# A change to a kernel

A Trainium2 kernel in Tile. Each change is traced through the code before it is run; then its result is given, and at the end why.

## The inputs

From the reference program:

~~~python
D_MODEL = 1024
BATCH = 1
SEQ = 1024
DEPTH = 2
HEAD_DIM = 64
BLOCK = 128
WINDOW = 128
GRID_W = 64
A_HEADS = 6
A_KV_HEADS = 2
B_HEADS = 6
B_KV_HEADS = 2
C_HEADS = 6
C_V_DIM = 2 * HEAD_DIM
X_HEADS = 4
MEM_LEN = 256
REL_HEADS = 6
REL_BUCKETS = 32
REL_MAX_DIST = 128
ROPE_THETA = 10000.0
EPS = 1e-6
NEG_INF = -1e30
N_EVEN = (DEPTH + 1) // 2
N_ODD = DEPTH // 2
EVEN_MIX = (A_HEADS + B_HEADS + X_HEADS) * HEAD_DIM
ODD_MIX = C_HEADS * C_V_DIM + X_HEADS * HEAD_DIM
EVEN_SPLITS = (A_HEADS * HEAD_DIM, A_KV_HEADS * HEAD_DIM, A_KV_HEADS * HEAD_DIM,
               B_HEADS * HEAD_DIM, B_KV_HEADS * HEAD_DIM, B_KV_HEADS * HEAD_DIM,
               X_HEADS * HEAD_DIM, EVEN_MIX)
ODD_SPLITS = (C_HEADS * HEAD_DIM, C_HEADS * HEAD_DIM, C_HEADS * HEAD_DIM, C_HEADS * HEAD_DIM,
              C_HEADS * C_V_DIM, X_HEADS * HEAD_DIM, ODD_MIX)
EVEN_IN = sum(EVEN_SPLITS)
ODD_IN = sum(ODD_SPLITS)
kernel_name = "hybrid_window_axial_diff_encoder"
def setup_inputs(seed: int = 0) -> dict:
    key = jax.random.key(seed)
    ks = jax.random.split(key, 21)
    f32 = jnp.float32
    nrm = lambda k, shape, s: jax.random.normal(k, shape, f32) * s
    gain = lambda k, shape: 1.0 + 0.02 * jax.random.normal(k, shape, f32)
    dinv = D_MODEL ** -0.5
    return {
        "x": nrm(ks[0], (BATCH, SEQ, D_MODEL), 1.0),
        "mem": nrm(ks[1], (BATCH, MEM_LEN, D_MODEL), 1.0),
        "rel_bias": nrm(ks[2], (REL_BUCKETS, REL_HEADS), 0.5),
        "mem_norm": gain(ks[3], (D_MODEL,)),
        "final_norm": gain(ks[4], (D_MODEL,)),
        "even_norm": gain(ks[5], (N_EVEN, D_MODEL)),
        "even_w_in": nrm(ks[6], (N_EVEN, D_MODEL, EVEN_IN), dinv),
        "even_sink": nrm(ks[7], (N_EVEN, A_HEADS), 1.0),
        "even_q_norm": gain(ks[8], (N_EVEN, HEAD_DIM)),
        "even_k_norm": gain(ks[9], (N_EVEN, HEAD_DIM)),
        "even_w_mem_kv": nrm(ks[10], (N_EVEN, D_MODEL, 2 * X_HEADS * HEAD_DIM), dinv),
        "even_w_out": nrm(ks[11], (N_EVEN, EVEN_MIX, D_MODEL), EVEN_MIX ** -0.5),
        "odd_norm": gain(ks[12], (N_ODD, D_MODEL)),
        "odd_w_in": nrm(ks[13], (N_ODD, D_MODEL, ODD_IN), dinv),
        "odd_lambda_q1": nrm(ks[14], (N_ODD, HEAD_DIM), 0.1),
        "odd_lambda_k1": nrm(ks[15], (N_ODD, HEAD_DIM), 0.1),
        "odd_lambda_q2": nrm(ks[16], (N_ODD, HEAD_DIM), 0.1),
        "odd_lambda_k2": nrm(ks[17], (N_ODD, HEAD_DIM), 0.1),
        "odd_subln": gain(ks[18], (N_ODD, C_V_DIM)),
        "odd_w_mem_kv": nrm(ks[19], (N_ODD, D_MODEL, 2 * X_HEADS * HEAD_DIM), dinv),
        "odd_w_out": nrm(ks[20], (N_ODD, ODD_MIX, D_MODEL), ODD_MIX ** -0.5),
    }
def setup_inputs(seed=0):
    import zlib
    import numpy as np
    out = dict(_drawn_inputs(seed))
    spreads = {}
    factors = {'mem_norm': 8.0,
     'final_norm': 23.778,
     'even_norm': 8.0,
     'even_sink': 8.0,
     'even_q_norm': 8.0,
     'even_k_norm': 8.0,
     'odd_norm': 4.071,
     'odd_lambda_q1': 200.0,
     'odd_subln': 200.0}
    for name, (base, spread) in spreads.items():
        noise = np.random.default_rng([zlib.crc32(name.encode()), seed]).standard_normal(out[name].shape)
        drawn = base * np.exp(spread * noise) if base else spread * noise
        out[name] = __import__('jax').numpy.asarray(drawn.astype(out[name].dtype))
    for name, factor in factors.items():
        out[name] = (out[name] * factor).astype(out[name].dtype)
    return out
~~~

## The kernel

This version passes the check below. Parts that the changes do not touch are left out, as marked.

~~~python
import math
from collections import deque
from contextlib import ExitStack, nullcontext
import numpy as np
import concourse.bass as bass
import concourse.tile as tile
from concourse import mybir
from concourse.masks import make_identity
from concourse._compat import with_exitstack
F32 = mybir.dt.float32
F32R = mybir.dt.float32r
AF = mybir.ActivationFunctionType
ALU = mybir.AluOpType
AX = mybir.AxisListType
P = 128
S = 1024
D = 1024
KT = 8
TT = 8
MEM = 256
EPS = 1e-6
BIG = 3.0e38
# ... lines 23 to 28 stand in the diff
    + [("xq%d" % p, [(1280 + p * P, P)]) for p in range(2)] + [("g%d" % m, [(1536 + m * P, P)]) for m in range(8)],
    [("q%d" % h, [(64 * h, 64), (384 + 64 * h, 64)]) for h in range(6)]
    + [("k%d" % h, [(768 + 64 * h, 64), (1152 + 64 * h, 64)]) for h in range(6)]
    + [("v%d" % h, [(1536 + h * P, P)]) for h in range(6)]
# ... lines 33 to 40 stand in the diff
        self.load = load
        self.done = set()
        self.loaded = {}
        self.cur = None
        self.step = -1
    def _load(self, i):
        if i < len(self.jobs) and i not in self.loaded:
            self.loaded[i] = self.load(self.jobs[i])
# ... lines 49 to 73 left out
        for _ in range(n):
            if not self._advance():
                return
    def ensure(self, *tags):
        for t in tags:
            while t not in self.done:
                if not self._advance():
                    if t in self.done:
                        break
                    raise RuntimeError("job %s is held back at step %d" % (t, self.step))
# ... lines 84 to 88 left out
def encoder_kernel(ctx, tc, A):
    nc = tc.nc
    PSUM = bass.MemoryType.PSUM
    DRAM = bass.MemoryType.DRAM
    def pool(stack, name, side="left", space=None):
# ... lines 94 to 96 left out
    const = pool(ctx, "const")
    wp = pool(ctx, "wp")
    sm = pool(ctx, "sm")
    ps = pool(ctx, "ps", space=PSUM)
    dr = pool(ctx, "dr", space=DRAM)
    def dma(out, in_, eng=None):
        if out.dtype == F32R and in_.dtype == F32R:
            out, in_ = out.bitcast(F32), in_.bitcast(F32)
        (eng or nc.sync).dma_start(out=out, in_=in_)
    ident = const.tile([P, P], F32, name="ident")
# ... lines 107 to 116 stand in the diff
    w_in = [A["w_in0"], A["w_in1"]]
    w_mem = [A["w_mem0"], A["w_mem1"]]
# ... lines 119 to 124 stand in the diff
    def ps_s(name):
        return ps.tile([P, 1024], F32, tag="S", name=name, bufs=2)
    def ps_t(name):
# ... lines 128 to 134 stand in the diff
    def load_w(src, fast=False, after=None):
        his, los = [], []
        for kh in range(2):
            raw = wp.tile([P, 4, P], F32, tag="wr", name="wr", bufs=2)
            dma(raw, src[:, 4 * kh:4 * kh + 4, :])
            hi = wp.tile([P, 4, P], F32R, tag="wh", name="wh", bufs=4)
            lo = wp.tile([P, 4, P], F32R, tag="wl", name="wl", bufs=4)
            with (tc.issue_after(after) if after is not None else nullcontext()):
                nc.vector.tensor_copy(hi, raw)
                (nc.vector if fast else nc.gpsimd).tensor_tensor(out=lo, in0=raw, in1=hi, op=ALU.subtract)
            his.append(hi)
            los.append(lo)
# ... lines 147 to 159 stand in the diff
        pend = []
        for c0 in range(0, ntok, 512):
            n = min(512, ntok - c0)
            acc = ps_a("acc")[:, :n]
            i = 0
# ... lines 165 to 171 stand in the diff
                            pend.extend(consume(c0, n, acc))
                        elif pend:
                            pend.pop(0)()
                        yield
        while pend:
            pend.pop(0)()
            yield
    def split_to(hi, lo, src, scale=None):
        if scale is None:
            nc.scalar.copy(hi, src)
            return nc.vector.tensor_tensor(out=lo, in0=src, in1=hi, op=ALU.subtract)
        else:
            nc.scalar.activation(hi, src, AF.Identity, scale=scale)
            return nc.vector.scalar_tensor_tensor(out=lo, in0=src, scalar=scale, in1=hi,
                                           op0=ALU.mult, op1=ALU.subtract)
    def norm_tile(xt, junk):
        ss = stat("ss")
        nc.scalar.activation(junk, xt, AF.Square, accum_out=ss)
        v = stat("v")
        nc.vector.tensor_scalar(out=v, in0=ss, scalar1=1.0 / D, scalar2=EPS, op0=ALU.mult, op1=ALU.add)
        r = stat("r")
        rstd_from(r, v, 1)
        return r
    def scale_tile(xt, r):
        nc.vector.tensor_scalar(out=xt, in0=xt, scalar1=r, scalar2=None, op0=ALU.mult)
    def transpose_tile(xt, hT, t):
        hh, hl = hT
        for j in range(2):
            T = ps_t("tx")
# ... lines 201 to 205 left out
            split_to(hh[:, 4 * j:4 * j + 4, o], hl[:, 4 * j:4 * j + 4, o], Tv)
    def bcast_row(pl, row, tag, bufs=1):
        t = pl.tile([P, D], F32, tag=tag, name=tag, bufs=bufs)
        dma(t, row.partition_broadcast(P))
        return t
    class Main:
        pass
# ... lines 213 to 219 stand in the diff
        return M.pl.tile([P, 512], dt, tag="sg", name=name, bufs=M.cfg["sg"])
    def new_q(M, name):
        n, b = M.cfg["Q"]
        return M.pl.tile([P, n], F32R, tag="Q", name=name, bufs=b)
    def new_k(M, name):
        return M.pl.tile([P, 1024], F32R, tag="K", name=name, bufs=M.cfg["K"])
    def new_kl(M, name):
        return M.pl.tile([P, 1024], F32R, tag="KL", name=name, bufs=M.cfg["KL"])
    def new_v(M, name):
        return M.pl.tile([P, 8, 2, P], F32R, tag="V", name=name, bufs=M.cfg["V"])
    def q_rows(dst, dc, hi, lo, src_half, hi_half, n=512):
        s = slice(src_half * 64, src_half * 64 + 64)
        a = slice(hi_half * 64, hi_half * 64 + 64)
        b = slice(64 - hi_half * 64, 128 - hi_half * 64)
        dma(dst[a, dc:dc + n], hi[s, :n])
        dma(dst[b, dc:dc + n], lo[s, :n])
    def k_rows(dst, dc, hi, src_half, n=512):
        s = slice(src_half * 64, src_half * 64 + 64)
        dma(dst[0:64, dc:dc + n], hi[s, :n])
        dma(dst[64:128, dc:dc + n], hi[s, :n])
    def v_consume(M, c0, n, acc, put):
        raw = sg(M, "vraw", F32)[:, :n]
# ... lines 242 to 260 left out
        def c(c0, n, acc):
            nc.scalar.activation(gt[:, c0:c0 + n], acc, AF.Silu)
            return []
        return c
    def new_gate(M):
        return M.pl.tile([P, S], F32, tag="gy", name="gy", bufs=M.cfg["gy"])
    def y_evac(M, acc, gt, hr, c0, n=256):
# ... lines 268 to 273 left out
    def run_steps(steps, jobs, hooks=None):
# ... lines 275 to 307 left out
    class Step:
# ... lines 309 to 311 left out
        fill = 0
    def qk(ps_ap, qt, qc, kh, kl, kvh, ks, n):
        r = slice(kvh * 64, kvh * 64 + 64)
        nc.tensor.matmul(ps_ap, qt[:, qc:qc + P], kh[:, ks:ks + n], start=True, stop=False)
        nc.tensor.matmul(ps_ap, qt[r, qc:qc + P], kl[r, ks:ks + n], start=False, stop=True)
# ... lines 317 to 324 stand in the diff
            if st.sub == 0:
                st.grp["pt"] = new_pt(M)
            h, lo = st.grp["pt"]
            for j in range(2):
                T = ps_t("te")
# ... lines 330 to 338 left out
            def c(c0, n, acc):
                hi = sg(M)
                nc.scalar.copy(hi[:, :n], acc)
                nc.vector.tensor_tensor(out=X["kl"][:, p, :], in0=acc, in1=hi[:, :n], op=ALU.subtract)
                for h in range(2):
                    k_rows(X["kh"][:, 2 * p + h, :], 0, hi, h, n)
                return []
# ... lines 346 to 356 left out
        steps = []
        for qb in range(8):
# ... lines 359 to 416 left out
    hl = r1.tile([P, KT, S], F32R, name="hl0")
    hT = (hh, hl)
    M = open_main(right, "right", 0)
    att = ExitStack()
    M.at = pool(att, "att0", "right")
    M.ebufs = 3
    top_stack = ExitStack()
    top = pool(top_stack, "top", "right")
    cosT = top.tile([P, S], F32, name="cosT")
    sinT = top.tile([P, S], F32, name="sinT")
    small = const.tile([P, N_SMALL], F32, name="small")
# ... lines 428 to 453 stand in the diff
            last[0] = split_to(hh[:, k, c], hl[:, k, c], T, small[:, C_GE + k:C_GE + k + 1])
    last = [None]
    def job(jobs, tag, src, run, after=-1):
        jobs.append(dict(tag=tag, src=src, run=run, after=after))
    fast = [True, None]
    ld = lambda j: load_w(j["src"], fast[0], fast[1])
# ... lines 460 to 495 stand in the diff
        return consume
    Bq = [None] * 6
    B = {}
    Aq = [None] * 6
    Ak = {}
    Xq = [None] * 4
    gates = {}
    def bk_dst(c0, f):
# ... lines 504 to 524 stand in the diff
            split_to(hi, lo, acc, -0.125)
            for h in range(2):
                g = 2 * p + h
                if Qs[g] is None:
                    Qs[g] = new_q(M, "q")
                q_rows(Qs[g], c0, hi, lo, h, hi_half(g))
            return []
        return c
    def ak_consume(c0, n, acc):
# ... lines 534 to 536 left out
        hi = sg(M)
        nc.scalar.copy(hi, acc)
        nc.vector.tensor_tensor(out=Ak["kl"][:, c0:c0 + 512], in0=acc, in1=hi, op=ALU.subtract)
# ... lines 540 to 542 left out
    def v_job(store, full):
        def run(w):
            store["v"] = new_v(M, "v")
            put = (put_v_full if full else put_v_kv)(store["v"])
            yield from proj_job(w, hT, S, lambda c0, n, acc: v_consume(M, c0, n, acc, put))
        return run
    def gate_job(m):
        def run(w):
            gates[m] = new_gate(M)
            yield from proj_job(w, hT, S, gate_consume(gates[m]))
# ... lines 553 to 572 stand in the diff
    gt(0, 7)
    add(0, jl, "bk", lambda w: proj_job(w, hT, S, rope_job(1, bk_dst)))
# ... lines 575 to 602 stand in the diff
            T = ps_t("tm")
        Tk = T[:, (k % 2) * 256:(k % 2) * 256 + 256]
# ... lines 605 to 625 stand in the diff
    nc.vector.tensor_copy(vs, vp[0:6, :])
    dma(vec_d, vs)
    dma(skew_d, bass.AP(vec_d.tensor, vec_d.offset, [[512, 6], [0, P], [1, 512]]))
# ... lines 629 to 635 stand in the diff
    le = const.tile([P, 2], F32, name="le")
    nc.scalar.activation(le, ls, AF.Exp)
    nlam = const.tile([P, 1], F32, name="nlam")
    nc.vector.tensor_scalar(out=nlam, in0=le[:, 1:2], scalar1=le[:, 0:1], scalar2=-LAM_INIT,
                            op0=ALU.subtract, op1=ALU.add)
    gs = const.tile([P, 1], F32, name="gs")
    nc.vector.tensor_scalar(out=gs, in0=gsub, scalar1=1.0 - LAM_INIT, scalar2=None, op0=ALU.mult)
    jobs.ensure("m3", "g7")
    fast[0] = False
    def skew_src(h):
        return bass.AP(skew_d.tensor, skew_d.offset + h * P * 512 + 127, [[511, P], [1, 384]])
# ... lines 647 to 662 stand in the diff
                       j * 512, 512)
                mn = stat("mn")
                nc.vector.tensor_reduce(out=mn, in_=Sp, op=ALU.min, axis=AX.X)
                et = new_e(M)
                z = stat("z")
# ... lines 668 to 674 stand in the diff
            if st.sub == 1:
                def s3(h=h, qb=qb, grp=grp):
                    ph, pl_ = grp["pt"]
                    acc = ps_a("ob")[:, :256]
                    n = 0
                    for kt in range(8):
                        for pt in (ph, pl_):
                            nc.tensor.matmul(acc, B["v"][:, kt, h // 3, :], pt[:, kt, :],
                                             start=(n == 0), stop=(n == 15))
# ... lines 684 to 708 stand in the diff
            e = [None]
# ... lines 710 to 717 stand in the diff
                z = stat("z2", 2)
                for j in range(2):
                    qb = 2 * p + j
                    lo, hi = max(0, qb - 1) * P, min(8, qb + 2) * P
                    c = lo - (qb - 1) * P
                    n = hi - lo
                    qk(Sp[:, j, c:c + n], Aq[h], qb * P, Ak["k"][h // 3], Ak["kl"], h // 3, lo, n)
                    nc.vector.tensor_tensor_reduce(out=et[:, j, c:c + n], in0=Sp[:, j, c:c + n],
                                                   in1=abias[h][:, c:c + n], scale=1.0,
                                                   scalar=nsink[:, h:h + 1], op0=ALU.add, op1=ALU.min,
                                                   accum_out=mn[:, j:j + 1])
                    nc.scalar.activation(et[:, j, c:c + n], et[:, j, c:c + n], AF.Exp,
                                         bias=mn[:, j:j + 1], scale=-1.0, accum_out=z[:, j:j + 1])
                es = stat("es", 2)
                nc.scalar.activation(es, mn, AF.Exp, bias=sinkb[:, h:h + 1], scale=1.0)
                nc.vector.tensor_tensor(out=z, in0=z, in1=es, op=ALU.add)
                rz = stat("rz2", 2)
                nc.vector.reciprocal(rz, z)
                for j in range(2):
# ... lines 737 to 748 stand in the diff
                    T = ps_t("ta")
                    for r in range(r0, r1_):
                        nc.tensor.transpose(T[:, r * P:(r + 1) * P], e[0][:, j, r * P:(r + 1) * P], ident)
                    Tv = T.rearrange("p (k c) -> p k c", k=4)[:, r0:r1_, :]
                    o = slice(j * P, j * P + P)
                    split_to(ph[:, j + r0:j + r1_, o], pl_[:, j + r0:j + r1_, o], Tv)
            st.s2 = s2
            def s3(h=h, p=p, grp=grp):
                ph, pl_ = grp["pt"]
                acc = ps_a("oa")[:, :256]
                seq = [(1, 0, 256), (2, 0, 256)]
# ... lines 760 to 764 left out
                for s, c, w in seq:
                    for pt in (ph, pl_):
                        nc.tensor.matmul(acc[:, c:c + w], Ak["v"][:, 2 * p - 1 + s, h // 3, :],
                                         pt[:, s, c:c + w], start=(n == 0), stop=(n == 2 * len(seq) - 1),
                                         skip_group_check=True)
# ... lines 770 to 780 stand in the diff
        if top_stack is not None and "bq2" in jobs.done and "topped" not in abias:
            top_stack.close()
            abias["topped"] = True
        if "g2" in jobs.done:
# ... lines 785 to 791 stand in the diff
    jobs.drain()
    top_stack.close()
    att.close()
    right.close()
    def out_proj(l, hT_next, stack):
        op = pool(stack, "op%d" % l, "right" if l == 0 else "left")
        if wpool[0] is None:
            (left if l == 0 else right).close()
            wpool[0] = pool(left if l == 0 else right, "wo%d" % l, "left" if l == 0 else "right")
        gb = bcast_row(op, A["odd_norm"][0] if l == 0 else A["final_norm"], "gb")
        while len(wout) < 16:
# ... lines 803 to 862 stand in the diff
    hh1 = r2.tile([P, KT, S], F32R, name="hh1")
    hl1 = r2.tile([P, KT, S], F32R, name="hl1")
# ... lines 865 to 870 left out
    hT = (hh1, hl1)
    M = open_main(left, "left", 1)
    M.at = M.pl
    M.ebufs = 4
    jl = []
    C = [dict() for _ in range(6)]
    gates = {}
# ... lines 878 to 882 left out
            def c(c0, n, acc):
                hi = sg(M)
                nc.scalar.copy(hi, acc)
                nc.vector.tensor_tensor(out=C[h]["kl"][:, c0:c0 + 512], in0=acc, in1=hi, op=ALU.subtract)
                for m in range(2):
                    k_rows(C[h]["k"][m], c0, hi, m)
                return []
            yield from proj_job(w, hT, S, c)
        return run
    def half_q(store, p, hi_half):
        def c(c0, n, acc):
            hi, lo = sg(M), sg(M)
            split_to(hi, lo, acc, -0.125)
            for m in range(2):
                q = new_q(M, "cq")
                store[(2 * p + m, c0 // 512)] = q
                q_rows(q, 0, hi, lo, m, hi_half(m))
# ... lines 900 to 910 stand in the diff
    for p in range(2):
        add(1, jl, "xq%d" % p, lambda w, p=p: proj_job(w, hT, S, half_q(Xq1, p, lambda m: m)))
    for tag, src, run in mem_jobs(M, 1, memT, X):
        job(jl, tag, src, run)
    gt(1, 6)
    gt(1, 7)
# ... lines 917 to 923 left out
    jobs = Jobs(jl, ld)
# ... lines 925 to 933 left out
    steps = x_steps(M, X, gates, 3, lambda h, qb: (Xq1[(h, qb // 4)], (qb % 4) * P), (ysc[1][0], ysc[1][1]))
    for st in steps:
        st.need = ("xq0", "xq1", "m3")
    for h in range(6):
        for qb in range(8):
# ... lines 939 to 988 left out
                    sq = M.pl.tile([P, 256], F32, tag="sq", name="sqc", bufs=2)
# ... lines 990 to 1021 left out
            steps.append(st)
    def hooks1(i):
        if "g5" in jobs.done:
# ... lines 1025 to 1031 stand in the diff
    jobs.drain()
    left.close()
    st1 = ExitStack()
# ... lines 1035 to 1037 left out
_INS = ["x", "mem", "rel_bias", "final_norm", "odd_norm"]
def _tiled(w, pieces):
    t = np.concatenate([w[:, c:c + n] for c, n in pieces], axis=1)
    return t.reshape(8, P, P).transpose(1, 0, 2)
def _layout(inputs):
    g = {k: np.asarray(v) for k, v in inputs.items()}
# ... lines 1044 to 1058 stand in the diff
def _constants():
    inv = (1.0 / (np.float32(10000.0) ** (np.arange(0, 32, 2, dtype=np.float32) / np.float32(32)))).astype(np.float32)
    t = np.arange(S)
    row = (t // 64).astype(np.float32)
# ... lines 1063 to 1074 stand in the diff
    large = 8 + (np.log(nf / np.float32(8)) / np.float32(math.log(16.0)) * np.float32(8)).astype(np.int32)
    large = np.minimum(large, 15)
    b = np.where(rel > 0, 16, 0) + np.where(n < 8, n, large)
    onehot = (np.arange(32)[:, None] == b[None, :]).astype(np.float32)
    r = np.arange(384)[None, :] - 128 - np.arange(128)[:, None]
    mask = np.where(np.abs(r) <= 128, 0.0, 1e30).astype(np.float32)
    return dict(cosT=cosT, sinT=sinT, onehot=onehot, mask=mask)
# ... lines 1082 to 1094 left out
~~~

## The check

Each version is built for the chip and then run in the instruction-level simulator with its race detector on. The run must end, and the outputs must be finite and agree with the reference within bounds. A version can fail by a data race, a semaphore race, a deadlock, NaN or inf, wrong values, a read of memory that it has not written, or a refusal by the build. The simulator fills memory that was never written with NaN and refuses most reads of bytes that still belong to an earlier tile. Tile gives a tile its slot at its first write; tiles of one tag take their slots in the order in which the code first writes them, while other ready work may be reordered; a deadlock over slots is found when the kernel is built.

## Change 1, to the kernel above

~~~diff
--- before.py
+++ after.py
@@ -23,6 +23,7 @@
 LAM_INIT = 0.8 - 0.6 * math.exp(-0.3 * 1)
 TOEP = 1920
 XPOS = (0, 2, 1, 3)
+EARLY = (6, 7)
 TILES = (
     [("aq%d" % p, [(p * P, P)]) for p in range(3)] + [("ak", [(384, P)]), ("av", [(512, P)])]
     + [("bq%d" % p, [(640 + p * P, P)]) for p in range(3)] + [("bk", [(1024, P)]), ("bv", [(1152, P)])]
@@ -33,8 +34,21 @@
     + [("xq%d" % p, [(2304 + p * P, P)]) for p in range(2)] + [("g%d" % m, [(2560 + m * P, P)]) for m in range(8)],
 )
 TIDX = [{n: i for i, (n, _) in enumerate(t)} for t in TILES]
-KORD = ((6, 7, 3, 4, 5, 0, 1, 2), (6, 7, 0, 1, 2, 3, 4, 5))
-C_SINK, C_FAR, C_LAM, C_QN, C_KN, C_SUB, C_GE, C_GM, N_SMALL = 0, 6, 18, 274, 275, 276, 277, 285, 293
+KORD = ((6, 7, 3, 0, 4, 1, 2, 5), (6, 7, 0, 1, 2, 3, 4, 5))
+C_SINK, C_FAR, C_QN, C_KN, C_SUB, C_GE, C_GM, C_BLK, N_SMALL = 0, 6, 18, 19, 20, 21, 29, 37, 39
+ALL = np.arange(P)
+ROPE = ALL.reshape(2, 2, 2, 16).transpose(2, 1, 3, 0).reshape(P)
+class Halves:
+    def __init__(self, tiles):
+        self.tiles = tiles
+    def __getitem__(self, idx):
+        p, k, c = idx
+        if isinstance(k, slice):
+            t = k.start // 4
+            k = slice(k.start - 4 * t, k.stop - 4 * t)
+        else:
+            t, k = divmod(k, 4)
+        return self.tiles[t][p, k, c]
 class Jobs:
     def __init__(self, jobs, load):
         self.jobs = jobs
@@ -107,10 +121,6 @@
     make_identity(nc, ident)
     ones2 = const.tile([P, 2], F32, name="ones2")
     nc.vector.memset(ones2, 1.0)
-    blk2 = const.tile([P, 2], F32, name="blk2")
-    nc.vector.memset(blk2, 0.0)
-    nc.vector.memset(blk2[0:64, 0:1], 1.0)
-    nc.vector.memset(blk2[64:128, 1:2], 1.0)
     nhalf = const.tile([P, 16], F32, name="nhalf")
     nc.vector.memset(nhalf, -0.5)
     x_d, out_d = A["x"][0], A["out"][0]
@@ -119,6 +129,8 @@
     w_out = [A["w_out0"], A["w_out1"]]
     ysc = [dr.tile([8, P, S], F32, name="ysc%d" % l) for l in range(2)]
     x1sc = dr.tile([S, D], F32, name="x1sc")
+    bq_d = [dr.tile([P, S], F32R, name="bq_d%d" % h) for h in range(6)]
+    aq_d = [dr.tile([P, S], F32R, name="aq_d%d" % h) for h in range(6)]
     memT_d = [dr.tile([P, KT, MEM], F32R, name="memT%d" % i) for i in range(2)]
     vec_d = dr.tile([6, 512], F32, name="vec_d")
     skew_d = dr.tile([6, P, 512], F32, name="skew_d")
@@ -128,7 +140,7 @@
         return ps.tile([P, 512], F32, tag="T", name=name, bufs=2)
     def ps_a(name):
         return ps.tile([P, 512], F32, tag="A", name=name, bufs=2)
-    def stat(name, n=1, bufs=4):
+    def stat(name, n=1, bufs=3):
         return sm.tile([P, n], F32, tag=name, name=name, bufs=bufs)
     def rstd_from(dst, var, n):
         nc.gpsimd.tensor_tensor(out=dst, in0=var, in1=nhalf[:, :n], op=ALU.pow)
@@ -147,13 +159,17 @@
         return his, los
     def load_wout(l, i, pl):
         nh, k = divmod(i, 8)
-        raw = wp.tile([P, 512], F32, tag="wr", name="wor", bufs=2)
+        tag, bufs = (("wr", 2), ("wh", 4), ("wl", 4))[(0, 1, 2, 1, 2)[i % 5]]
+        raw = wp.tile([P, 512], F32, tag=tag, name="wor", bufs=bufs)
         dma(raw, w_out[l][KORD[l][k], :, nh * 512:(nh + 1) * 512])
         hi = pl.tile([P, 512], F32R, tag="woh", name="woh", bufs=16)
         lo = pl.tile([P, 512], F32R, tag="wol", name="wol", bufs=16)
         nc.scalar.copy(hi, raw)
-        nc.gpsimd.tensor_tensor(out=lo, in0=raw, in1=hi, op=ALU.subtract)
+        (nc.gpsimd if i % 2 else nc.vector).tensor_tensor(out=lo, in0=raw, in1=hi, op=ALU.subtract)
         return hi, lo
+    lastmm = [None]
+    def after_fill():
+        return tc.issue_after(lastmm[0].ins) if lastmm[0] is not None else nullcontext()
     def proj_job(w, hT, ntok, consume):
         hh, hl = hT
         his, los = w
@@ -165,7 +181,7 @@
             for k in range(KT):
                 wh, wl = his[k // 4][:, k % 4, :], los[k // 4][:, k % 4, :]
                 for a, b in ((wh, hh), (wh, hl), (wl, hh)):
-                    nc.tensor.matmul(acc, a, b[:, k, c0:c0 + n], start=(i == 0), stop=(i == 23))
+                    lastmm[0] = nc.tensor.matmul(acc, a, b[:, k, c0:c0 + n], start=(i == 0), stop=(i == 23))
                     i += 1
                     if i % 8 == 0:
                         if i == 24:
@@ -213,7 +229,7 @@
     def open_main(stack, side, l):
         M = Main()
         M.pl = pool(stack, "main%d" % l, side)
-        M.cfg = (dict(Q=(1024, 8), K=2, KL=1, V=2, gy=2, sg=5) if l == 0
+        M.cfg = (dict(Q=(1024, 4), K=4, KL=2, V=2, gy=4, sg=3) if l == 0
                  else dict(Q=(512, 6), K=4, KL=2, V=2, gy=2, sg=3))
         return M
     def sg(M, name="sg", dt=F32R):
@@ -317,8 +333,8 @@
     def new_e(M):
         return M.at.tile([P, 1024], F32, tag="e", name="e", bufs=M.ebufs)
     def new_pt(M):
-        h = M.at.tile([P, 8, 256], F32R, tag="PTh", name="PTh", bufs=1)
-        lo = M.at.tile([P, 8, 256], F32R, tag="PTl", name="PTl", bufs=1)
+        h, lo = (Halves([M.at.tile([P, 4, 256], F32R, tag="PT%s%d" % (c, j), name="PT" + c, bufs=1)
+                         for j in range(2)]) for c in "hl")
         return h, lo
     def dense_s2(M, e, st):
         def f():
@@ -428,26 +444,23 @@
     dma(small, A["small"])
     sinkb = small[:, C_SINK:C_SINK + 6]
     gsub = small[:, C_SUB:C_SUB + 1]
+    blk2 = small[:, C_BLK:C_BLK + 2]
     xts = []
     for t in range(TT):
-        xt = M.pl.tile([P, D], F32, tag="Q", name="xt", bufs=8)
+        xt = M.pl.tile([P, D], F32, tag=("Q", "K")[t // 4], name="xt", bufs=4)
         xts.append(xt)
     def load_x(t):
-        dma(xts[t], x_d[t * P:(t + 1) * P, :], nc.sync if t % 2 == 0 else nc.scalar)
+        dma(xts[t], x_d[t * P:(t + 1) * P, :])
     memt = M.pl.tile([P, 2, D], F32, tag="V", name="memt", bufs=2)
-    for t in range(4):
-        load_x(t)
-    for t in range(2):
-        dma(memt[:, t, :], A["mem"][0, t * P:(t + 1) * P, :], nc.scalar)
-    for t in range(4, 8):
-        load_x(t)
     def x_half(th):
         ts = range(4 * th, 4 * th + 4)
         for t in ts:
-            r = norm_tile(xts[t], ps_s("junk"))
+            r = norm_tile(xts[t], new_e(M))
             scale_tile(xts[t], r)
         for k in range(KT):
-            T = ps_t("tx")
+            if k % 3 == 0:
+                T2 = ps_s("tx2")
+            T = ps_t("tx") if k % 3 == 2 else T2[:, (k % 3) * 512:(k % 3) * 512 + 512]
             for i, t in enumerate(ts):
                 nc.tensor.transpose(T[:, i * P:(i + 1) * P], xts[t][:, k * P:(k + 1) * P], ident)
             c = slice(th * 512, th * 512 + 512)
@@ -460,36 +473,36 @@
     def rope_job(idx, dst):
         gcol = gq if idx == 0 else small[:, C_KN:C_KN + 1]
         def consume(c0, n, acc):
-            qg, sq, rot = sg(M, "qg", F32), sg(M, "sq", F32), sg(M, "rot", F32)
+            qg, rot = (top.tile([P, 512], F32, tag=n_, name=n_, bufs=1) for n_ in ("qg", "rot"))
+            sq = sg(M, "sq", F32)
+            nc.scalar.activation(sq, acc, AF.Square)
             nc.scalar.activation(qg, acc, AF.Identity, scale=gcol)
-            nc.scalar.activation(sq, acc, AF.Square)
-            for b in range(4):
-                o = b * 32
-                dma(rot[o:o + 16, :], qg[o + 16:o + 32, :])
-                dma(rot[o + 16:o + 32, :], qg[o:o + 16, :])
+            for a, b in ((slice(0, 64), slice(64, 128)), (slice(64, 128), slice(0, 64))):
+                nc.scalar.activation(rot[a, :], acc[b, :], AF.Identity, scale=gcol[b, :])
             cs = slice(c0, c0 + 512)
+            nc.gpsimd.tensor_tensor(out=qg, in0=qg, in1=cosT[:, cs], op=ALU.mult)
+            nc.gpsimd.tensor_tensor(out=rot, in0=rot, in1=sinT[:, cs], op=ALU.mult)
             st = {}
             def d1():
                 T = ps_t("ssq")
-                for i in range(4):
-                    nc.tensor.matmul(T[:, 2 * i:2 * i + 2], sq[:, i * P:(i + 1) * P], blk2,
-                                     start=True, stop=True)
+                with after_fill():
+                    for i in range(4):
+                        nc.tensor.matmul(T[:, 2 * i:2 * i + 2], sq[:, i * P:(i + 1) * P], blk2,
+                                         start=True, stop=True)
                 v = stat("v8", 8, 2)
                 nc.vector.tensor_scalar(out=v, in0=T[:, 0:8], scalar1=1.0 / 64, scalar2=EPS,
                                         op0=ALU.mult, op1=ALU.add)
                 r = stat("r8", 8, 2)
                 rstd_from(r, v, 8)
-                st["r"] = r
-                nc.gpsimd.tensor_tensor(out=qg, in0=qg, in1=cosT[:, cs], op=ALU.mult)
-                nc.gpsimd.tensor_tensor(out=rot, in0=rot, in1=sinT[:, cs], op=ALU.mult)
+                R = st["R"] = sg(M, "rr", F32)
+                nc.scalar.copy(R.rearrange("p (t d h) -> p t h d", t=4, h=2),
+                               r.rearrange("p (t h) -> p t h", h=2).unsqueeze(3).to_broadcast([P, 4, 2, 64]))
                 nc.vector.tensor_tensor(out=qg, in0=qg, in1=rot, op=ALU.add)
             def d2():
                 T = ps_t("rbc")
-                rv = st["r"].rearrange("p (t h) -> p t h", h=2)
-                nc.scalar.copy(sq.rearrange("p (t h d) -> p t h d", t=4, h=2),
-                               rv.unsqueeze(3).to_broadcast([P, 4, 2, 64]))
-                for i in range(4):
-                    nc.tensor.transpose(T[:, i * P:(i + 1) * P], sq[:, i * P:(i + 1) * P], ident)
+                with after_fill():
+                    for i in range(4):
+                        nc.tensor.transpose(T[:, i * P:(i + 1) * P], st["R"][:, i * P:(i + 1) * P], ident)
                 nc.vector.tensor_tensor(out=rot, in0=qg, in1=T, op=ALU.mult)
                 dst(c0, rot)
             return [d1, lambda: None, d2]
@@ -504,21 +517,35 @@
         if "k" not in B:
             B["k"] = [new_k(M, "bk0"), new_k(M, "bk1")]
             B["kl"] = new_kl(M, "bkl")
-        hi = sg(M)
-        nc.scalar.copy(hi, f)
-        nc.vector.tensor_tensor(out=B["kl"][:, c0:c0 + 512], in0=f, in1=hi, op=ALU.subtract)
+        hi, lo = sg(M), sg(M)
+        split_to(hi, lo, f)
+        c = slice(c0, c0 + 512)
         for h in range(2):
-            k_rows(B["k"][h], c0, hi, h)
+            dma(B["k"][h][0:64, c], hi[h::2, :])
+            dma(B["k"][h][64:128, c], hi[h::2, :])
+            dma(B["kl"][64 * h:64 * h + 64, c], lo[h::2, :])
     def bq_dst(p):
         def f_(c0, f):
             hi, lo = sg(M), sg(M)
             split_to(hi, lo, f)
+            c = slice(c0, c0 + 512)
             for h in range(2):
                 g = 2 * p + h
-                if Bq[g] is None:
-                    Bq[g] = new_q(M, "bq")
-                q_rows(Bq[g], c0, hi, lo, h, g // 3)
+                a = 64 * (g // 3)
+                dma(bq_d[g][a:a + 64, c], hi[h::2, :])
+                dma(bq_d[g][64 - a:128 - a, c], lo[h::2, :])
         return f_
+    def load_q(store, src, h):
+        store[h] = new_q(M, "q")
+        dma(store[h], src[h])
+    def aq_consume(p):
+        def c(c0, n, acc):
+            hi, lo = sg(M), sg(M)
+            split_to(hi, lo, acc, -0.125)
+            for h in range(2):
+                q_rows(aq_d[2 * p + h], c0, hi, lo, h, (2 * p + h) // 3)
+            return []
+        return c
     def q_consume(Qs, p, hi_half):
         def c(c0, n, acc):
             hi, lo = sg(M), sg(M)
@@ -553,20 +580,26 @@
         return run
     X = {}
     jl = []
-    NX, NB, NA = 8, 48, 24
+    NX = 8
+    seq = [("B", 0, qb) for qb in range(8)]
+    bs = [("B", h, qb) for h in range(1, 6) for qb in range(8)]
+    as_ = [("A", h, p) for h in range(6) for p in range(4)]
+    for i in range(4):
+        for c in "BBABBABBABBABBAA":
+            seq.append((as_ if c == "A" else bs).pop(0))
+    def last_step(kind, h):
+        return max(i for i, x in enumerate(seq) if x[:2] == (kind, h))
     def add(l, jl, tag, run, after=-1):
         job(jl, tag, w_in[l][TIDX[l][tag]], run, after)
     def aq(p, after):
-        add(0, jl, "aq%d" % p, lambda w: proj_job(w, hT, S, q_consume(Aq, p, lambda g: g // 3)), after)
+        add(0, jl, "aq%d" % p, lambda w: proj_job(w, hT, S, aq_consume(p)), after)
     def bq(p, after):
         add(0, jl, "bq%d" % p, lambda w: proj_job(w, hT, S, rope_job(0, bq_dst(p))), after)
     def gt(l, m, after=-1):
         add(l, jl, "g%d" % m, gate_job(m), after)
     for p in range(2):
         add(0, jl, "xq%d" % p, lambda w, p=p: proj_job(w, hT, S, q_consume(Xq, p, lambda g: g % 2)))
-    mem_h = M.at.tile([P, KT, MEM], F32R, tag="PTh", name="mem_h", bufs=1)
-    mem_l = M.at.tile([P, KT, MEM], F32R, tag="PTl", name="mem_l", bufs=1)
-    memT = (mem_h, mem_l)
+    memT = mem_h, mem_l = new_pt(M)
     for tag, src, run in mem_jobs(M, 0, memT, X):
         job(jl, tag, src, run)
     gt(0, 6)
@@ -575,28 +608,37 @@
     bq(0, -1)
     add(0, jl, "bv", v_job(B, False))
     bq(1, -1)
-    bq(2, NX)
-    gt(0, 3, NX + 1)
-    add(0, jl, "av", v_job(Ak, False), NX + 1)
-    gt(0, 4, NX + 1)
-    aq(0, NX + 14)
-    gt(0, 5, NX + 20)
-    aq(1, NX + 17)
-    gt(0, 0, NX + 20)
-    aq(2, NX + 33)
-    add(0, jl, "ak", lambda w: proj_job(w, hT, S, ak_consume), NX + NB)
-    gt(0, 1, NX + NB + 2)
-    gt(0, 2, NX + NB + 11)
+    bq(2, -1)
+    gt(0, 3, 1)
+    add(0, jl, "ak", lambda w: proj_job(w, hT, S, ak_consume), NX)
+    add(0, jl, "av", v_job(Ak, False), NX)
+    aq(0, NX)
+    gt(0, 0, NX)
+    aq(1, NX)
+    gt(0, 4, NX + 2)
+    gt(0, 1, NX + 4)
+    aq(2, NX)
+    gt(0, 5, NX + last_step("B", 1) + 2)
+    gt(0, 2, NX + last_step("A", 1) + 2)
     jobs = Jobs(jl, ld)
     gq = const.tile([P, 1], F32, name="gq")
     nc.vector.tensor_scalar(out=gq, in0=small[:, C_QN:C_QN + 1], scalar1=-0.125, scalar2=None, op0=ALU.mult)
     nsink = const.tile([P, 6], F32, name="nsink")
     nc.vector.tensor_scalar(out=nsink, in0=sinkb, scalar1=-1.0, scalar2=None, op0=ALU.mult)
+    for t in range(4):
+        load_x(t)
     x_half(0)
     fast[1] = last[0].ins
     jobs._load(0)
+    for t in range(4, 8):
+        load_x(t)
+    x_half(1)
+    fast[1] = None
+    jobs._load(1)
     for t in range(2):
-        r = norm_tile(memt[:, t, :], ps_s("junk"))
+        dma(memt[:, t, :], A["mem"][0, t * P:(t + 1) * P, :])
+    for t in range(2):
+        r = norm_tile(memt[:, t, :], new_e(M))
         scale_tile(memt[:, t, :], r)
     for k in range(KT):
         if k % 2 == 0:
@@ -605,21 +647,20 @@
         for t in range(2):
             nc.tensor.transpose(Tk[:, t * P:(t + 1) * P], memt[:, t, k * P:(k + 1) * P], ident)
         split_to(mem_h[:, k, :], mem_l[:, k, :], Tk, small[:, C_GM + k:C_GM + k + 1])
-    x_half(1)
-    fast[1] = None
     X["kh"] = M.at.tile([P, 4, MEM], F32R, tag="e", name="xkh", bufs=3)
-    X["kl"] = top.tile([P, 2, MEM], F32R, name="xkl")
+    X["kl"] = M.pl.tile([P, 2, MEM], F32R, tag="KL", name="xkl", bufs=2)
     X["v"] = M.pl.tile([P, 2, 4, P], F32R, tag="V", name="xv", bufs=2)
-    dma(cosT, A["cosT"], nc.gpsimd)
-    dma(sinT, A["sinT"], nc.gpsimd)
+    dma(cosT, A["cosT"])
+    dma(sinT, A["sinT"])
     jobs.ensure("xq1")
-    dma(memT_d[0], mem_h)
-    dma(memT_d[1], mem_l)
+    for i in range(2):
+        for j in range(2):
+            dma(memT_d[i][:, 4 * j:4 * j + 4, :], memT[i].tiles[j])
     tab = const.tile([32, 6], F32, name="tab")
-    dma(tab, A["rel_bias"], nc.gpsimd)
+    dma(tab, A["rel_bias"])
     nc.vector.tensor_scalar(out=tab, in0=tab, scalar1=-1.0, scalar2=None, op0=ALU.mult)
     oh = sg(M, "oh", F32)[:32, :]
-    dma(oh, A["onehot"], nc.gpsimd)
+    dma(oh, A["onehot"])
     vp = ps_t("vp")
     nc.tensor.matmul(vp[0:6, :], tab, oh, start=True, stop=True)
     vs = sg(M, "vs", F32)[:6, :]
@@ -629,7 +670,8 @@
     far = const.tile([P, 2, 6], F32, name="far")
     nc.vector.tensor_scalar(out=far, in0=small[:, C_FAR:C_FAR + 12].rearrange("p (a b) -> p a b", a=2), scalar1=-1.0, scalar2=None, op0=ALU.mult)
     lp = sg(M, "lp", F32)[:, :128].rearrange("p (a b) -> p a b", a=2)
-    lamt = small[:, C_LAM:C_LAM + 256].rearrange("p (a b) -> p a b", a=4)
+    lamt = sg(M, "lamt", F32)[:, :256].rearrange("p (a b) -> p a b", a=4)
+    dma(lamt, A["lam"])
     nc.vector.tensor_tensor(out=lp, in0=lamt[:, 0::2, :], in1=lamt[:, 1::2, :], op=ALU.mult)
     ls = const.tile([P, 2], F32, name="ls")
     nc.vector.tensor_reduce(out=ls, in_=lp, op=ALU.add, axis=AX.X)
@@ -647,16 +689,20 @@
     steps = x_steps(M, X, gates, 3, lambda h, qb: (Xq[h], qb * P), (ysc[0][0], ysc[0][1]))
     for st in steps:
         st.need = ("xq0", "xq1", "m3")
-    for h in range(6):
-        for qb in range(8):
+    load_q(Bq, bq_d, 0)
+    bgrp = {}
+    if True:
+        def b_step(h, qb):
             st = Step()
             st.sub = qb % 2
-            st.fill = 1
+            st.fill = 3 if h == 0 else 1
             if st.sub == 0:
-                grp = {}
-            st.grp = grp
+                bgrp["g"] = {}
+            grp = st.grp = bgrp["g"]
             e = [None]
             def s1(h=h, qb=qb, e=e):
+                if qb == 2 and h < 5:
+                    load_q(Bq, bq_d, h + 1)
                 Sp = ps_s("sb")
                 for j in range(2):
                     qk(Sp[:, j * 512:(j + 1) * 512], Bq[h], qb * P, B["k"][h // 3], B["kl"], h // 3,
@@ -668,7 +714,7 @@
                 nc.scalar.activation(et, Sp, AF.Exp, bias=mn, scale=-1.0, accum_out=z)
                 rz = stat("rz")
                 nc.vector.reciprocal(rz, z)
-                nc.vector.tensor_scalar(out=et, in0=et, scalar1=rz, scalar2=None, op0=ALU.mult)
+                nc.gpsimd.tensor_tensor(out=et, in0=et, in1=rz.to_broadcast([P, 1024]), op=ALU.mult)
                 e[0] = et
             st.s1 = s1
             st.s2 = dense_s2(M, e, st)
@@ -684,25 +730,25 @@
                             n += 1
                     y_evac(M, acc, gates[3 + h // 2], h % 2, (qb - 1) * P)
                     if h % 2 == 1 and qb == 7:
-                        dma(ysc[0][2 + h // 2], gates[3 + h // 2])
+                        dma(ysc[0][KORD[0].index(3 + h // 2)], gates[3 + h // 2])
                 st.s3 = s3
                 st.need3 = ("bv", "g%d" % (3 + h // 2))
             st.need = ("bk", "bq%d" % (h // 2))
-            steps.append(st)
+            return st
     abias = {}
     def a_bias(h):
         if "mask" not in abias:
             ab = pool(top_stack, "ab", "right")
             mask = ab.tile([P, 384], F32, name="mask")
-            dma(mask, A["mask"], nc.gpsimd)
+            dma(mask, A["mask"])
             abias["mask"], abias["pool"] = mask, ab
         mask = abias["mask"]
         t = abias["pool"].tile([P, 384], F32, tag="ab", name="ab", bufs=2)
         dma(t, skew_src(h))
         nc.gpsimd.tensor_tensor(out=t, in0=t, in1=mask, op=ALU.add)
         abias[h] = t
-    for h in range(6):
-        for p in range(4):
+    if True:
+        def a_step(h, p):
             st = Step()
             st.fill = 1
             grp = {}
@@ -710,8 +756,12 @@
             def s1(h=h, p=p, e=e):
                 if p == 0 and h == 0:
                     a_bias(0)
+                    load_q(Aq, aq_d, 0)
                 if p == 1 and h < 5:
                     a_bias(h + 1)
+                if p == 3 and h < 5:
+                    jobs.ensure("aq%d" % ((h + 1) // 2))
+                    load_q(Aq, aq_d, h + 1)
                 Sp = ps_s("sa").rearrange("p (j c) -> p j c", j=2)
                 et = M.at.tile([P, 2, 384], F32, tag="e", name="ea", bufs=3)
                 mn = stat("mn2", 2)
@@ -737,12 +787,13 @@
                     qb = 2 * p + j
                     lo, hi = max(0, qb - 1) * P, min(8, qb + 2) * P
                     c = lo - (qb - 1) * P
-                    nc.vector.tensor_scalar(out=et[:, j, c:c + hi - lo], in0=et[:, j, c:c + hi - lo],
-                                            scalar1=rz[:, j:j + 1], scalar2=None, op0=ALU.mult)
+                    ej = et[:, j, c:c + hi - lo]
+                    nc.gpsimd.tensor_tensor(out=ej, in0=ej, in1=rz[:, j:j + 1].to_broadcast([P, hi - lo]), op=ALU.mult)
                 e[0] = et
             st.s1 = s1
             def s2(p=p, e=e, grp=grp):
-                ph, pl_ = grp["pt"] = new_pt(M)
+                ph, pl_ = grp["pt"] = [M.at.tile([P, 4, 256], F32R, tag="PT%s%d" % (c, p % 2), name="PTa", bufs=1)
+                                       for c in "hl"]
                 for j in range(2):
                     qb = 2 * p + j
                     r0, r1_ = (1 if qb == 0 else 0), (2 if qb == 7 else 3)
@@ -770,11 +821,13 @@
                         n += 1
                 y_evac(M, acc, gates[h // 2], h % 2, p * 256)
                 if h % 2 == 1 and p == 3:
-                    dma(ysc[0][5 + h // 2], gates[h // 2])
+                    dma(ysc[0][KORD[0].index(h // 2)], gates[h // 2])
             st.s3 = s3
             st.need = ("ak", "av", "aq%d" % (h // 2))
             st.need3 = ("g%d" % (h // 2),)
-            steps.append(st)
+            return st
+    for kind, h, i in seq:
+        steps.append((b_step if kind == "B" else a_step)(h, i))
     wout = {}
     wpool = [None]
     def hooks0(i):
@@ -785,7 +838,7 @@
             if wpool[0] is None:
                 left.close()
                 wpool[0] = pool(left, "wo0", "left")
-            for _ in range(3):
+            for _ in range(4):
                 if len(wout) < 16:
                     wout[len(wout)] = load_wout(0, len(wout), wpool[0])
     run_steps(steps, jobs, hooks0)
@@ -803,60 +856,78 @@
             wout[len(wout)] = load_wout(l, len(wout), wpool[0])
         ysv = ysc[l].rearrange("m p (t c) -> t p m c", c=P)
         src = x_d if l == 0 else x1sc
-        def ld(t):
-            yr = op.tile([P, 8, P], F32, tag="yr", name="yr", bufs=2)
-            for a, b in ((0, 7), (7, 8)):
-                dma(yr[:, a:b, :], ysv[t][:, a:b, :])
+        ne = EARLY[l]
+        def chunk(t):
+            his, los = [], []
+            for kh in range(2):
+                raw = wp.tile([P, 4, P], F32, tag="wr", name="yr", bufs=2)
+                hi = wp.tile([P, 4, P], F32R, tag="wh", name="yh", bufs=4)
+                lo = wp.tile([P, 4, P], F32R, tag="wl", name="yl", bufs=4)
+                for a, b in (((0, 4),), ((4, ne), (ne, 8)))[kh]:
+                    o = slice(a - 4 * kh, b - 4 * kh)
+                    dma(raw[:, o, :], ysv[t][:, a:b, :])
+                    nc.scalar.copy(hi[:, o, :], raw[:, o, :])
+                    nc.vector.tensor_tensor(out=lo[:, o, :], in0=raw[:, o, :], in1=hi[:, o, :],
+                                            op=ALU.subtract)
+                his.append(hi)
+                los.append(lo)
+            return his, los
+        def xres(t):
             xr = op.tile([P, D], F32, tag="xr", name="xr", bufs=2)
             dma(xr, src[t * P:(t + 1) * P, :])
-            return yr, xr
-        def split(yr):
-            yh = op.tile([P, 8, P], F32R, tag="yh", name="yh", bufs=2)
-            yl = op.tile([P, 8, P], F32R, tag="yl", name="yl", bufs=2)
-            for a, b in ((0, 7), (7, 8)):
-                nc.scalar.copy(yh[:, a:b, :], yr[:, a:b, :])
-                nc.vector.tensor_tensor(out=yl[:, a:b, :], in0=yr[:, a:b, :], in1=yh[:, a:b, :],
-                                        op=ALU.subtract)
-            return yh, yl
-        def mm(acc, yh, yl, ks):
+            return xr
+        def mm(acc, ch, ks):
             for nh in range(2):
                 for k in ks:
+                    yh, yl = ch[0][k // 4][:, k % 4, :], ch[1][k // 4][:, k % 4, :]
                     wh, wl = wout[nh * 8 + k]
                     for n, (a, b) in enumerate(((yh, wh), (yh, wl), (yl, wh))):
-                        nc.tensor.matmul(acc[:, nh * 512:(nh + 1) * 512], a[:, k, :], b,
+                        nc.tensor.matmul(acc[:, nh * 512:(nh + 1) * 512], a, b,
                                          start=(k == 0 and n == 0), stop=(k == 7 and n == 2))
         pend = None
-        lds = [ld(0), ld(1)]
-        spl = [(split(yr), xr) for yr, xr in lds]
+        chs = [chunk(0), chunk(1)]
         accs = {}
         for t in range(2):
             accs[t] = ps_s("po")
-            mm(accs[t], *spl[t][0], range(7))
+            mm(accs[t], chs[t], range(ne))
+        xrs = {0: xres(0), 1: xres(1)}
         for t in range(TT):
-            (yh, yl), xr = spl[t]
+            xr = xrs[t]
             if t < 2:
                 acc = accs[t]
-                mm(acc, yh, yl, [7])
+                mm(acc, chs[t], range(ne, 8))
             else:
                 acc = ps_s("po")
-                mm(acc, yh, yl, range(8))
+                mm(acc, chs[t], range(8))
             if t + 2 < TT:
-                yr, xr2 = ld(t + 2)
-                spl.append((split(yr), xr2))
+                chs.append(chunk(t + 2))
+                xrs[t + 2] = xres(t + 2)
             if pend is not None:
                 transpose_tile(pend[0], hT_next, pend[1])
                 pend = None
             x1 = op.tile([P, D], F32, tag="x1", name="x1", bufs=2)
-            nc.vector.tensor_tensor(out=x1, in0=acc, in1=xr, op=ALU.add)
-            if l == 0:
-                dma(x1sc[t * P:(t + 1) * P, :], x1)
             xs = op.tile([P, D], F32, tag="xs", name="xs", bufs=2)
-            r = norm_tile(x1, xs)
-            nc.vector.scalar_tensor_tensor(out=xs, in0=x1, scalar=r, in1=gb, op0=ALU.mult, op1=ALU.mult)
+            nh = 2 if t == TT - 1 else 1
+            hs = [slice(i * D // nh, (i + 1) * D // nh) for i in range(nh)]
+            ss = stat("ssn", 2)
+            for i, h in enumerate(hs):
+                nc.vector.tensor_tensor(out=x1[:, h], in0=acc[:, h], in1=xr[:, h], op=ALU.add)
+                nc.scalar.activation(xs[:, h], x1[:, h], AF.Square, accum_out=ss[:, i:i + 1])
+                if l == 0:
+                    dma(x1sc[t * P:(t + 1) * P, h], x1[:, h])
+            if nh == 2:
+                nc.vector.tensor_tensor(out=ss[:, 0:1], in0=ss[:, 0:1], in1=ss[:, 1:2], op=ALU.add)
+            v = stat("v")
+            nc.vector.tensor_scalar(out=v, in0=ss[:, 0:1], scalar1=1.0 / D, scalar2=EPS, op0=ALU.mult, op1=ALU.add)
+            r = stat("r")
+            rstd_from(r, v, 1)
+            for h in hs:
+                nc.vector.scalar_tensor_tensor(out=xs[:, h], in0=x1[:, h], scalar=r, in1=gb[:, h],
+                                               op0=ALU.mult, op1=ALU.mult)
+                if l == 1:
+                    dma(out_d[t * P:(t + 1) * P, h], xs[:, h])
             if l == 0:
                 pend = (xs, t)
-            else:
-                dma(out_d[t * P:(t + 1) * P, :], xs)
         if pend is not None:
             transpose_tile(pend[0], hT_next, pend[1])
     r2 = pool(right, "r2", "right")
@@ -900,11 +971,10 @@
             return []
         return c
     X = {}
-    mem_h = M.pl.tile([P, KT, MEM], F32R, tag="PTh", name="mem_h1", bufs=1)
-    mem_l = M.pl.tile([P, KT, MEM], F32R, tag="PTl", name="mem_l1", bufs=1)
-    memT = (mem_h, mem_l)
-    dma(mem_h, memT_d[0])
-    dma(mem_l, memT_d[1])
+    memT = new_pt(M)
+    for i in range(2):
+        for j in range(2):
+            dma(memT[i].tiles[j], memT_d[i][:, 4 * j:4 * j + 4, :])
     X["kh"] = M.pl.tile([P, 4, MEM], F32R, tag="K", name="xkh1", bufs=M.cfg["K"])
     X["kl"] = M.pl.tile([P, 2, MEM], F32R, tag="KL", name="xkl1", bufs=M.cfg["KL"])
     X["v"] = M.pl.tile([P, 2, 4, P], F32R, tag="V", name="xv1", bufs=M.cfg["V"])
@@ -1025,7 +1095,7 @@
             if wpool[0] is None:
                 right.close()
                 wpool[0] = pool(right, "wo1", "right")
-            for _ in range(3):
+            for _ in range(4):
                 if len(wout) < 16:
                     wout[len(wout)] = load_wout(1, len(wout), wpool[0])
     run_steps(steps, jobs, hooks1)
@@ -1044,15 +1114,18 @@
     out = {n: np.ascontiguousarray(g[n]) for n in _INS}
     for l, nm in enumerate(("even", "odd")):
         w = g[nm + "_w_in"][0]
-        out["w_in%d" % l] = np.ascontiguousarray(np.stack([_tiled(w, p) for _, p in TILES[l]]))
+        out["w_in%d" % l] = np.ascontiguousarray(
+            np.stack([_tiled(w, p)[:, :, ROPE if n[:2] in ("bq", "bk") else ALL] for n, p in TILES[l]]))
         w = g[nm + "_w_mem_kv"][0]
         out["w_mem%d" % l] = np.ascontiguousarray(np.stack([_tiled(w, [(i * P, P)]) for i in range(4)]))
         out["w_out%d" % l] = np.ascontiguousarray(g[nm + "_w_out"][0].reshape(8, P, D))
     row = lambda v: np.broadcast_to(v.reshape(1, -1), (P, v.size))
     cols = [row(g["even_sink"][0]), row(g["rel_bias"][15]), row(g["rel_bias"][31])]
-    cols += [row(g["odd_lambda_" + n][0]) for n in ("q1", "k1", "q2", "k2")]
-    cols += [np.tile(g["even_q_norm"][0], 2)[:, None], np.tile(g["even_k_norm"][0], 2)[:, None],
-             g["odd_subln"][0][:, None], g["even_norm"][0].reshape(8, P).T, g["mem_norm"].reshape(8, P).T]
+    lam = [row(g["odd_lambda_" + n][0]) for n in ("q1", "k1", "q2", "k2")]
+    out["lam"] = np.ascontiguousarray(np.stack(lam, axis=1))
+    cols += [np.tile(g["even_q_norm"][0], 2)[ROPE, None], np.tile(g["even_k_norm"][0], 2)[ROPE, None],
+             g["odd_subln"][0][:, None], g["even_norm"][0].reshape(8, P).T, g["mem_norm"].reshape(8, P).T,
+             np.stack([1 - np.arange(P) % 2, np.arange(P) % 2], axis=1).astype(np.float32)]
     out["small"] = np.ascontiguousarray(np.concatenate(cols, axis=1))
     out.update(_constants())
     return out
@@ -1063,12 +1136,11 @@
     col = (t % 64).astype(np.float32)
     cosT = np.zeros((P, S), np.float32)
     sinT = np.zeros((P, S), np.float32)
-    for d in range(64):
-        half, pair, j = d // 32, (d % 32) // 16, d % 16
-        ang = ((row if half == 0 else col) * inv[j]).astype(np.float32)
-        for h in range(2):
-            cosT[h * 64 + d] = np.cos(ang)
-            sinT[h * 64 + d] = np.sin(ang) * (-1.0 if pair == 0 else 1.0)
+    for i, c in enumerate(ROPE):
+        d = c % 64
+        ang = ((row if d < 32 else col) * inv[d % 16]).astype(np.float32)
+        cosT[i] = np.cos(ang)
+        sinT[i] = np.sin(ang) * (-1.0 if i < 64 else 1.0)
     rel = np.arange(-255, 257)
     n = np.abs(rel)
     nf = np.maximum(n, 1).astype(np.float32)
~~~

### Trace

1. The hunks, in order.
- Constants: `EARLY`, new `KORD[0]`, the `C_*` columns, `ROPE`, class `Halves`.
- `blk2` moves from memsets to columns of `small`.
- DRAM tiles `bq_d[0..5]` and `aq_d[0..5]`, each [128,1024].
- `stat` bufs 4 to 3; `load_wout` cycles tags wr/wh/wl; `lastmm`/`after_fill` add issue edges.
- Layer 0 `cfg`: Q 8 to 4, K 2 to 4, KL 1 to 2, gy 2 to 4, sg 5 to 3.
- `new_pt` makes two half tiles per part, tags PTh0, PTh1, PTl0, PTl1.
- `xts` over tags Q and K; `junk` moves to tag e; `x_half` uses S and T banks.
- `rope_job`: `qg` and `rot` in `top` with bufs=1, rotation by ScalarE; `bk_dst`, `bq_dst`, new `load_q` and `aq_consume`.
- Job list, `seq`, prologue order, `xkl` to KL, `lam` as an input.
- B and A steps become functions; normalisation moves to gpsimd; `load_q` calls are added.
- `out_proj` uses chunks and split tails; layer 1 mem loads by halves; host layout.

2. Column counts. Sink 6, two rel rows 12, then 1, 1, 1, 8, 8, 2 give 39. `C_QN` = 18, `C_KN` = 19, `C_SUB` = 20, `C_GE` = 21, `C_GM` = 29, `C_BLK` = 37. The host appends in that order. `blk2` is written by `dma(small, A["small"])`, before `x_half` and any rope. Closed.

3. Head layout. `ROPE` comes from axes (head, half, pair, j) permuted to (pair, half, j, head), so pair 0 occupies 0..63 and head is index mod 2. Swapping halves 0..63 and 64..127 is then the rotation, and `gcol[b, :]` belongs to the source rows. `sinT` is negative for i < 64, matching pair 0. `hi[h::2, :]` picks one head, with the same dimension order for q and k. The partition step is in dim 0 of a DMA source. Closed.

4. Do `qg` and `rot` with one slot make a cycle? Chunk 0 leaves `[d1, noop, d2]`. In chunk 1, i=8 runs d1, i=16 runs the no-op, and i=24 calls consume for c0=512 while d2 is pending. The second `qg` therefore waits for d2's read of the first. That d2 needs `st["R"]`, a T bank, and sg slots for hi and lo. The sg first writes are sq1, rr1, sq2, hi1, lo1: hi1 takes sq1's slot after d1, and lo1 takes rr1's slot after d2's transposes. `after_fill` points to a matmul already traced. None needs the second `qg`, and ready work may overtake it, so no cycle appears here.

5. GpSimd operands. `rz.to_broadcast([P, 1024])`, `et`, `qg`, `rot`, `cosT` and `sinT` are all in SBUF. The Trainium skill's PSUM page bars GpSimd from PSUM, and none of these is there. The ScalarE rotation reads `acc` in PSUM and writes SBUF. Closed.

6. Step sequence. The 16-letter pattern has 10 B and 6 A; four rounds give 40 and 24, matching `bs` and `as_`. `KORD[0].index` gives slots 2, 4, 7 for gates 3, 4, 5 and 3, 5, 6 for gates 0, 1, 2. Together with slots 0 and 1, the x heads fill all eight. Early range 0..5 uses gates 6, 7, 3, 0, 4, 1; the late pair is 2 and 5. Closed.

7. Who writes `bq_d[g]` before each `load_q(Bq, bq_d, ...)`? The writer is `bq_dst(p)`: `dma(bq_d[g][a:a + 64, c], hi[h::2, :])` and its lo partner, run by job `bq%d`.
- Middle loads: the first A step follows h=1, qb=1, and it needs `ak`, listed after bq1 and bq2. At h=1, qb=2 the load of head 2 comes after bq1. The load of head 1 at h=0, qb=2 follows `st.need` with bq0. These close.
- The A loads: step (0,0) needs aq0, and later ones carry `jobs.ensure("aq%d" % ((h + 1) // 2))`. These close too.

8. The first B load is different. `load_q(Bq, bq_d, 0)` stands at the level of the kernel body, directly after the `st.need = ("xq0", "xq1", "m3")` loop, so it is traced before any call of `run_steps`. Which jobs have been traced by then? The printed calls are `jobs.ensure("xq1")` and `jobs.ensure("m3", "g7")`, plus weight loads by `jobs._load`. The list order is xq0, xq1, the mem jobs, g6, g7, bk, bq0. `ensure` advances only while its tag is missing from `done`, so it stops when g7 is done. The job bk lies next and bq0 after it. The body of `_advance` is left out, but nothing printed would run two whole further jobs after g7.

9. Consequence with numbers. `load_q` does `store[h] = new_q(M, "q")` and `dma(store[h], src[h])`, a read of all 128 by 1024 fp32 of `bq_d[0]`. No instruction before it writes one byte there. Tile tracks dependencies from the traced accesses, so bq0's later DMA writes become writes after this read, not its source. Q slots do not change that: four Xq tiles fill the tag and Bq[0] waits for Xq[0], but waiting on a slot gives no edge to bq0's DMAs.

10. Is Bq[0] loaded again? In `s1` the load is `if qb == 2 and h < 5: load_q(Bq, bq_d, h + 1)`, which starts at head 1. So all eight h=0 steps feed `Bq[0]` to `qk`. `st.need` with bq0 runs the job before `s1` but does not reload the tile. The old code wrote `Bq[g]` in SBUF inside the job and had no such read.

11. Other places. In the prologue, `mem_h[:, k, :]` goes through `Halves` to tile k // 4, and `memT[i].tiles[j]` is written out whole after being filled. `top_stack` may be reused by `a_bias`; the hook closes it once bq2 is done, and the order of hook and `s1` in `run_steps` is left out, so that remains open.

12. Weighing. The fault in steps 8 to 10 holds on every schedule, because the traced order itself puts the read first. The open point in step 11 is only possible. The forecast is a read of `bq_d[0]` before anything wrote it; the simulator's NaN fill in that memory would be the next sign if the read itself were let through.

Verdict before the run: it reads memory that it has not written, or goes out of bounds (chance of passing: 6 in 100).

### Result

The version produced NaN or inf.

~~~text
NonfiniteError: bq_d0_81 has 131072 nan elements, 100%
~~~

## Trying a fix

Steps 8 to 10 found this fault. The message names `bq_d0_81` with 131072 NaN elements, which is 128 by 1024, the whole of `bq_d[0]`: `load_q(Bq, bq_d, 0)` reads it before `bq0` writes it. The load has to follow that job, as the first A load does.

~~~diff
--- before.py
+++ after.py
@@ -690,5 +690,4 @@
     for st in steps:
         st.need = ("xq0", "xq1", "m3")
-    load_q(Bq, bq_d, 0)
     bgrp = {}
     if True:
@@ -702,4 +701,6 @@
             e = [None]
             def s1(h=h, qb=qb, e=e):
+                if qb == 0 and h == 0:
+                    load_q(Bq, bq_d, 0)
                 if qb == 2 and h < 5:
                     load_q(Bq, bq_d, h + 1)
~~~

The need `bq0` of the first B step puts all writes of `bq_d[0]` before the load in `s1`, so Tile orders the read after them. Tag Q then holds at most the current and next B and A heads, four tiles for four slots. The X heads are released as their steps end. What remains is a fault that the NaN hid; that looks less likely than a pass. Chance of passing: 83 in 100.

The patched version passed the check.

The run confirms that the load inside `s1` follows the writes of bq0; the patched version was not run on a chip. The patch cures the fault. The forecast rests on `st.need` in the left-out `run_steps`, which it did not say. The load of head 2 at h=1, qb=2 still leans on list order; `jobs.ensure`, as in the A steps, would state it.

## Why change 1 failed

The deciding rule comes from the code and the result: a DRAM scratch tile must have its writer traced before its reader, because Tile takes dependencies from traced accesses. Before the change, the job itself filled `Bq[g]` in SBUF, and `st.need` brought the job before its use. A chip would be harmed too (not run): all eight h=0 steps would use whatever bytes lay in DRAM.

The trace in hindsight. The forecast was right that the version fails and at which read; the verdict named a read of unwritten memory, while the check reported NaN. Steps 8 to 10 decided it, and they hold. Step 12 placed the refusal of the read before the NaN fill; the message shows the fill. Step 8 rested on the left-out body of `_advance`, and the 100% NaN settles that none of bq0's writes to `bq_d[0]` came before the read. Step 7 relied on `st.need` acting in the left-out `run_steps`; the pass of the patched version, whose first load rests on the same need, bears that out. As to the doubt of step 11 over `top_stack`, the patched version left that order alone and passed, so it did no harm in that run.

To carry over. When a change moves a tile that a job used to fill in SBUF into a DRAM scratch with a separate reload, check that each reload, the first above all, is traced after the job that writes it.
